# A change to a kernel

A Trainium2 kernel in Tile. Each change is traced through the code before it is run; then its result is given, and at the end why.

## The inputs

From the reference program:

~~~python
D_MODEL = 1024
BATCH = 1
SEQ = 512
DEPTH = 1
GRID_W = 64
CTX_LEN = 256
EPS = 1e-6
MLA_HEADS = 4
MLA_Q_LORA = 256
MLA_KV_LORA = 128
MLA_NOPE = 128
MLA_ROPE = 64
MLA_V = 128
MLA_WIDTH = MLA_HEADS * MLA_V
ROPE_BASE = 10000.0
ATTN_BLOCK = 128
HG_HEADS = 4
HG_K = 128
HG_V = 64
HG_WIDTH = HG_HEADS * HG_V
HG_CHUNK = 64
FN_GROUPS = 4
FN_GROUP_DIM = 64
FN_WIDTH = FN_GROUPS * FN_GROUP_DIM
MIX_WIDTH = MLA_WIDTH + HG_WIDTH + FN_WIDTH
FFN_HIDDEN = -(-8 * D_MODEL // (3 * 256)) * 256
O_CQ = 0
O_CKV = O_CQ + MLA_Q_LORA
O_KR = O_CKV + MLA_KV_LORA
O_HQ = O_KR + MLA_ROPE
O_HFF = O_HQ + HG_HEADS * HG_K
O_HFB = O_HFF + HG_HEADS * HG_K
O_HI = O_HFB + HG_HEADS * HG_K
O_HG = O_HI + HG_WIDTH
O_FN = O_HG + HG_WIDTH
IN_WIDTH = O_FN + FN_WIDTH
DEPTH_2 = 2
D_FF = 4 * D_MODEL
NORM_EPS = 1e-6
N_EVEN = (DEPTH_2 + 1) // 2
N_ODD = DEPTH_2 // 2
GDN_HEADS = 8
GDN_HEAD_DIM = 64
GDN_WIDTH = GDN_HEADS * GDN_HEAD_DIM
GDN_CONV = 4
GDN_CHUNK = 64
SC_CONV = 3
NSA_HEADS = 16
def setup_inputs(seed=0):
    out = dict(first_inputs(seed))
    for name, value in second_inputs(seed + 1).items():
        if name != "x":
            out[name + "_2"] = value
    return out
def setup_inputs(seed=0):
    import zlib
    import numpy as np
    out = dict(_drawn_inputs(seed))
    spreads = {}
    factors = {'norm1_g': 4.46,
     'q_norm_g': 8.0,
     'kv_norm_g': 8.0,
     'hg_norm_g': 7.572,
     'mix_norm_2': 38.477,
     'mlp_norm_2': 200.0,
     'final_norm_2': 190.141,
     'ev_o_norm_2': 200.0,
     'od_cmp_pos_2': 200.0,
     'norm2_g': 8.0,
     'od_cmp_k_w1_2': 23.272,
     'od_cmp_k_w2_2': 23.176,
     'od_w_in_2': 8.0,
     'od_cmp_v_w1_2': 8.0,
     'od_cmp_v_w2_2': 8.0,
     'od_w_out_2': 8.0}
    for name, (base, spread) in spreads.items():
        noise = np.random.default_rng([zlib.crc32(name.encode()), seed]).standard_normal(out[name].shape)
        drawn = base * np.exp(spread * noise) if base else spread * noise
        out[name] = jnp.asarray(drawn.astype(out[name].dtype))
    for name, factor in factors.items():
        out[name] = (out[name] * factor).astype(out[name].dtype)
    return out
~~~

## The kernel

This version passes the check below. Parts that the changes do not touch are left out, as marked.

~~~python
# ... lines 1 to 5 stand in the diff
from concourse import mybir
F32 = mybir.dt.float32
F32R = mybir.dt.float32r
U32 = mybir.dt.uint32
I32 = mybir.dt.int32
AF = mybir.ActivationFunctionType
OP = mybir.AluOpType
AX = mybir.AxisListType
PSUM = bass.MemoryType.PSUM
D = 1024
T = 512
# ... lines 17 to 42 left out
NCST = _cst_cols()
NCST2 = _cst2_cols()
TAB = ["mcos", "msin"]
class Body:
    def __init__(self, tc, I, O, dbg=None, stop=None):
        self.tc, self.nc, self.I, self.O = tc, tc.nc, I, O
        self.dbg = dbg or {}
        self.stop = stop
        self.side, self.ticks, self.done = [], 1, set()
    def pool(self, name, bufs, **k):
        return self.es.enter_context(self.tc.tile_pool(name=name, bufs=bufs, reuse_waits="tile", **k))
    def tags(self, **k):
        for n, bufs in k.items():
            self.pools[n] = self.pool(n, bufs)
    def psum(self, **k):
        for n, bufs in k.items():
            self.pools[n] = self.pool(n, bufs, space=PSUM)
    def t(self, tag, shape, dtype=F32, name=None):
        return self.pools[tag].tile(list(shape), dtype, name=name or tag, tag=tag)
    def sm(self, shape, dtype=F32, name="sm"):
        return self.psm_.tile(shape, dtype, name=name, tag="sm")
    def bank(self, shape=(128, 512), name="bk", tag="b"):
        return self.pools[tag].tile(list(shape), F32, name=name, tag=tag)
    def bank2(self, shape=(128, 1024), name="bb"):
        return self.pools["bb"].tile(list(shape), F32, name=name, tag="bb")
    def debug(self, name, ap, dst=None):
        if name in self.dbg:
            d = self.O[name] if dst is None else dst(self.O[name])
            self.nc.sync.dma_start(d, ap)
    def split(self, hi, lo, src):
        self.nc.scalar.copy(hi, src)
        self.nc.vector.tensor_tensor(lo, src, hi.bitcast(F32), OP.subtract)
    def wload(self, name, idx, kt, w, eng=None):
        nc = self.nc
        n = kt * w
        self.tick()
        raw = self.praw.tile([128, n], F32, name="raw", tag="raw")
        nc.sync.dma_start(raw, self.I[name][idx])
        hi = self.phi.tile([128, n], F32R, name="whi", tag="whi")
        lo = self.plo.tile([128, n], F32R, name="wlo", tag="wlo")
        nc.scalar.copy(hi, raw)
        (eng or nc.vector).tensor_tensor(lo, raw, hi.bitcast(F32), OP.subtract)
        return hi.rearrange("p (k w) -> p k w", k=kt), lo.rearrange("p (k w) -> p k w", k=kt)
    def tick(self):
        for _ in range(self.ticks):
            if self.side:
                self.side.pop(0)()
# ... lines 90 to 94 left out
    def fmg(self, out, W, c0, cn, h, cols=slice(None)):
        wh, wl = W
        kt = wh.shape[1]
        for k in range(kt):
            self.mm3(out, wh[:, k, c0:c0 + cn], wl[:, k, c0:c0 + cn], h[0](k)[:, cols], h[1](k)[:, cols],
                     k == 0, k == kt - 1)
            yield
    def fm(self, *a, **k):
# ... lines 103 to 109 stand in the diff
            try:
                d = next(e[1])
                e[0] = d if isinstance(d, str) else n + d
            except StopIteration:
                self.lights.remove(e)
        def force():
            light(next(e for e in self.lights if due(e, True)))
        with self.tc.manual_schedule(engines={mybir.EngineType.PE}):
            for need in heavy:
                n += 1
                for e in list(self.lights):
                    if due(e):
                        light(e)
                while need and need not in self.done:
# ... lines 124 to 135 stand in the diff
        nc = self.nc
        nc.vector.tensor_scalar(v, ss, 1.0 / n, 1e-6, op0=OP.mult, op1=OP.add)
        nc.vector.tensor_scalar(r.bitcast(I32), v.bitcast(I32), -0.5, float(0x5f3759df), op0=OP.mult, op1=OP.add)
        for _ in range(3):
            nc.vector.tensor_tensor(a, r, r, OP.mult)
# ... lines 141 to 143 left out
    def rsq_sm(self, ss, n, w):
        t = self.prs.tile([128, 3, 8], F32, name="rs", tag="rs")
        return self.rsq(ss, n, *[t[:, i, :w] for i in range(3)])
    def by_token(self, out, sq, n=1, sel=None):
        w = sq(0).shape[1] // 128
        sel = self.ones[:, 0:1] if sel is None else sel
# ... lines 150 to 154 left out
    def spread(self, out, r, D, lhs=None):
        w = r.shape[1]
        lhs = self.ones if lhs is None else lhs
        self.nc.vector.tensor_tensor(D.rearrange("p (t i) -> p t i", t=w), self.ident[:, None, :].to_broadcast([128, w, 128]),
                                     r[:, :, None].to_broadcast([128, w, 128]), OP.mult)
# ... lines 160 to 162 left out
    def vcol(self, n, i=None):
        v, (o, w) = (self.vec, VEC[n]) if n in VEC else (self.vec2, VEC2[n])
        return v[:, o:o + w] if i is None else v[:, o + i:o + i + 1]
    def phase(self):
        st = ExitStack()
        self.es = st
        return st
    def run(self):
        with ExitStack() as es:
            self.es = es
            self.pools = {}
            self.pc = self.pool("cst", 1)
# ... lines 175 to 177 left out
            self.psm_ = self.pool("sm", 12)
            self.prs = self.pool("rs", 2)
            self.tags(s=12, w=5)
            for ph in (self.block1, self.ffn1, self.gdn, self.mlp0, self.nsa, self.mlp1):
                if ph == self.ffn1:
                    self.pn = self.pool("pn", 1)
                    cst2 = self.pn.tile([128, NCST2], F32, name="cst2")
                    self.nc.sync.dma_start(cst2, self.I["cst2"])
                    self.vec2 = self.pn.tile([128, NV2], F32, name="vec2")
# ... lines 187 to 192 stand in the diff
                    return
    def block1(self):
        self.tags(hp0=3, hp1=3, hw0=4, hw1=4, st0=3, st1=3, fc=2, V=2, o=4)
        self.p1 = self.pool("p1", 1)
        outer = self.es
        with self.phase():
            self.psum(b=2, hb0=1, hb1=1, bb=2)
            self.block1_in(self.start())
        with self.phase():
            self.psum(b=2, bb=3)
# ... lines 203 to 205 left out
    def mod_piece(self, pm, g, k, half):
        nc = self.nc
        raw = self.praw.tile([128, 1024], F32, name="raw", tag="raw")
        c = g * 2048 + half * 1024
        nc.sync.dma_start(raw, self.I["w_mod"][k * 128:(k + 1) * 128, c:c + 1024])
        for j in range(2):
            q = 32 * (2 * half + j)
            nc.tensor.matmul(pm[q:q + 32, :], self.cs[:, k, :], raw[:, j * 512:(j + 1) * 512], start=k == 0, stop=k == 7)
    def mod_turn(self, pm, g):
        nc = self.nc
        sm = self.t("w", [128, 512], name="mods")
        nc.vector.tensor_copy(sm, pm)
        pt = self.bank((128, 4, 128), name="pmt")
# ... lines 219 to 225 left out
    def start(self):
        nc, I = self.nc, self.I
        self.vec = self.pc.tile([128, NV], F32, name="vec")
        nc.sync.dma_start(self.vec, I["vec"])
        xt, ct = [self.t("s", [128, 4, 512]) for _ in range(2)], self.t("s", [128, 8, 256])
# ... lines 231 to 234 left out
        self.cs = self.p1.tile([128, 8, 32], F32, name="cs")
# ... lines 236 to 240 left out
        self.ident = c("ident")
# ... lines 242 to 277 left out
        G = self.p1.tile([128, 8, 2], F32, name="G1")
# ... lines 279 to 297 left out
    def block1_in(self, modulate_ctx):
# ... lines 299 to 302 left out
        def gates(d, blk):
            F, FC = self.t("s", [128, 4, 4, 128], name="F"), self.t("fc", [128, 2, 4, 128])
            for m in range(4):
                W = self.wload("w_in", blk + m, 8, 128)
# ... lines 307 to 312 left out
        def project(blk, h, evac):
            W = self.wload("w_in", blk, 8, 128)
            z = self.bank(name="z")
            self.fm(z, W, 0, 128, h)
            evac(z)
# ... lines 318 to 322 left out
        def token_major(blk, n, evac):
            W = [self.wload("w_tm", blk + i, 4, 256) for i in range(2)]
            for t in range(n):
                z = self.bank(name="zt")[:, :256]
                for i in range(2):
                    self.tm(z, W[i], self.hx if t < 4 else self.hc, slice((t % 4) * 128, (t % 4) * 128 + 128),
                            k0=4 * i, last=i == 1)
                evac(t, z)
        def latent():
            t = self.t("s", [128, 2, 768], name="ckv")
            self.ckv, self.kr = t[:, 0], t[:, 1]
            for m, dst in ((0, self.ckv), (1, self.kr)):
                W = self.wload("w_in", 12 + m, 8, 128)
# ... lines 336 to 367 left out
    def hg_levels(self, d, KB, QA, F, n, score):
# ... lines 369 to 372 left out
        for l in range(7):
# ... lines 374 to 377 left out
            nb = n * 64 // m
# ... lines 379 to 394 left out
        pt = self.bank((128, 4, 128), name="kbt", tag=f"hb{d}")
        for h in range(4):
            nc.tensor.transpose(pt[:, h], KBc[:, h], self.ident)
        kt = self.t(f"hw{d}", [128, 4, 128], name="kt")
# ... lines 399 to 415 left out
        S = None
        for c in ((0, 1), (1, 0))[d]:
            S = self.hg_advance(d, KC[:, c], self.V(4 + c), Tt[:, c], S)
        F, Q = flat(F4), flat(self.Q)
# ... lines 420 to 487 left out
        cat = self.t("s", [128, 2, 2, 512], F32R, name="cat")
# ... lines 489 to 525 left out
        W = self.wload("w_fourier", 0, 2, 256)
        cat = self.t("s", [128, 2, 2, 512], F32R, name="cat")
# ... lines 528 to 539 left out
    def mla_prepare(self):
# ... lines 541 to 547 left out
        ss = self.bank2(name="ss")
# ... lines 549 to 562 left out
        KS = self.t("s", [128, 2, 768], F32R, name="KS")
        KS = [KS[:, 0], KS[:, 1]]
        self.split(KS[0], KS[1], self.kr)
        q = [lambda k: qn[:, 0, k], lambda k: qn[:, 1, k]]
        W = self.wload("w_uqr", 0, 2, 256)
        QS = self.t("s", [128, 4, 512], F32R, name="QS")
# ... lines 569 to 579 left out
        self.kvn, self.qn, self.KS, self.QS = kvn, q, KS, QS
    def mla(self):
        nc = self.nc
        kvn, q, KS, QS = self.kvn, self.qn, self.KS, self.QS
        W = self.wload("w_ukv", 0, 1, 1024)
# ... lines 585 to 592 left out
        def head(h):
            K = self.t("s", [128, 2, 768], F32R, name="KN")
# ... lines 595 to 601 left out
            QN = QNs[-1][:, h % 2]
# ... lines 603 to 607 left out
        for h in range(4):
            if h % 2 == 0:
                cat = self.t("s", [128, 2, 2, 512], F32R, name="cat")
                self.cat_at.append([cat[:, 0], cat[:, 1]])
            K, QN = nxt
# ... lines 613 to 615 left out
    def mla_head(self, h, K, KS, QN, QS, mV, ohi, olo):
        nc = self.nc
        scale = 1.0 / math.sqrt(192.0)
        for qt in range(4):
            t = slice(qt * 128, qt * 128 + 128)
            S = self.bank2(name="S")
# ... lines 622 to 628 left out
            P = self.t("hp0", [128, 768], name="P")
# ... lines 630 to 632 left out
            pt = S.rearrange("p (j t) -> p j t", j=8)
            for j in range(6):
                nc.tensor.transpose(pt[:, j], P[:, j * 128:(j + 1) * 128], self.ident)
            PT = self.t("hp1", [128, 6, 128], name="PTs")
# ... lines 637 to 641 left out
    def block1_out(self):
        nc = self.nc
        self.cat = [lambda k, i=i: (self.cat_at[k // 2][i] if k < 4 else (self.cat_hg, self.cat_fn)[k // 2 - 2][i])[:, k % 2]
                    for i in range(2)]
# ... lines 646 to 650 left out
        for m in range(8):
            W = self.wload("w_out", m, 8, 128)
# ... lines 653 to 657 left out
        ps = self.bank2(name="ss")[:, :512]
# ... lines 659 to 661 left out
        G = self.pc.tile([128, 8], F32, name="G2")
# ... lines 663 to 681 left out
    def mlp(self, groups, hidden, down, evac):
# ... lines 683 to 687 left out
        def go_down(c, hid):
            for q in range(4):
                W = self.wload(*down(c, q), 256)
# ... lines 691 to 702 left out
    def prenorm(self, k, acc):
# ... lines 704 to 706 left out
        nc.vector.scalar_tensor_tensor(self.h[1](k), x, g, self.h[0](k).bitcast(F32), op0=OP.mult, op1=OP.subtract)
        for a, s in acc:
            self.sumsq(a, x, k, 1.0 if s is None else s[:, k:k + 1])
    def nt(self, name):
        return self.pn.tile([128, 512], F32, name=name, tag=name)
    @property
    def rB(self):
        for _ in self.rB_steps():
            pass
        return self._rB
    def rB_steps(self):
        if callable(self._rB):
# ... lines 719 to 725 stand in the diff
            self.done.add("rB")
        self._rB = f
    def spread_sb(self, ps, r, name):
        self.spread(ps, r, self.nt("rv"))
        t = self.nt(name)
        self.nc.scalar.copy(t, ps)
        return t
    def ffn1(self):
        nc = self.nc
        self.psum(b=2, c=4, ss=2)
        acc = [self.nt("acc"), self.nt("rv")]
        g = self.pc.tile([128, 8], F32, name="G3")
        nc.vector.tensor_tensor(g, self.vcol("fng"), self.vcol("mixn")[:, :8], OP.mult)
        groups = [[20, 21]] + [list(range(i, i + 4)) for i in range(0, 20, 4)]
        def hidden(j, hi, lo):
            z = [self.bank(name="gu", tag="c") for _ in range(2)]
            if j == groups[0][0]:
                W = [self.wload("w_gu", 2 * j + i, 8, 128) for i in range(2)]
# ... lines 744 to 746 left out
            else:
                for i in range(2):
                    self.fm(z[i], self.wload("w_gu", 2 * j + i, 8, 128), 0, 128, self.h)
# ... lines 750 to 761 left out
        def f():
            ps = self.bank(name="ss", tag="g")
            s0, s1 = self.by_token(ps, lambda k: acc[0]), self.by_token(ps[:, 4:], lambda k: acc[1])
            r = self.rsq_sm(s0, D, 4)
            v = self.sm([128, 4])
            nc.vector.tensor_tensor(v, r, r, OP.mult)
            nc.vector.tensor_tensor(v, v, s1, OP.mult)
            rB = self.rsq_sm(v, D, 4)
            nc.vector.tensor_tensor(rB, rB, r, OP.mult)
            yield 8
            self._rB = self.spread_sb(ps, rB, "rB")
            self.done.add("rB")
            yield "f2"
            ps = self.bank(name="rs", tag="g")
            self.spread(ps, r, self.t("w", [128, 512], name="rv"))
            rx = self.nt("acc")
            nc.scalar.copy(rx, ps)
            for k in range(8):
                nc.vector.scalar_tensor_tensor(self.x(k), self.x(k), self.vcol("fng", k), rx, op0=OP.mult, op1=OP.mult)
        self._rB = f
    def gdn(self):
        nc = self.nc
        self.tags(cv=2, p=8, t2=5, l=5, S=1)
        self.psum(b=2, g=3, sc=2, lv=1)
        self.pv = self.pool("vv", 1)
        self.wq, self.half, self.ke, self.cb, self.cat = [], [], [], [], []
        def heavy():
            yield from self.front_first()
            for n in "z0 z1 f1 z2 f2 z3 f3 s0 s1 s2 s3".split():
                yield from {"f": self.front, "z": self.silu_z, "s": self.short_conv}[n[0]](int(n[1]))
            self.done.add("h")
            yield "r0"
            self.cats = [lambda k, i=i: (self.cb[i] if k < 4 else self.cat[i])[:, k % 4] for i in range(2)]
            yield from self.mix_part("ev_out", self.cats)
# ... lines 796 to 812 left out
    def mix_part(self, w, c):
        for m in range(8):
            z = self.bank(name="z")
            yield from self.fmg(z, self.wload(w, m, 6, 128), 0, 128, c)
            self.nc.vector.tensor_tensor(self.x(m), self.x(m), z, OP.add)
    def mix_out(self, w, c, layer, n=1):
        nc = self.nc
        acc = self.nt("acc")
        for m in range(8):
            if m % n == 0:
                W = self.wload(*w(m))
            z = self.bank(name="z")
            self.fm(z, W, m % n * 128, 128, c)
            nc.vector.tensor_tensor(self.x(m), self.x(m), z, OP.add)
            self.debug(f"x2m_{layer}", self.x(m), lambda o: o[:, m])
            if m == 0:
                self.gains(self.vcol("mlpn")[:, 8 * layer:8 * layer + 8])
            self.prenorm(m, [(acc, None)])
        self.norm_of(acc)
    def sv(self, n, name):
        return self.pv.tile([128, n], F32, name=name, tag=name)
    def narrow(self, name, w, out, tag="b"):
        nc = self.nc
        raw = self.praw.tile([128, 8, w], F32, name="raw", tag="raw")
        nc.sync.dma_start(raw, self.I[name][0].rearrange("p (k w) -> p k w", k=8))
        W = self.phi.tile([128, 8, 2, w], F32R, name="whi", tag="whi")
        self.split(W[:, :, 0], W[:, :, 1], raw)
        z = self.bank(name="zn", tag=tag)[:2 * w]
        for k in range(8):
            for i in range(2):
                nc.tensor.matmul(z, W[:, k].rearrange("p i w -> p (i w)"), self.h[i](k), start=k + i == 0, stop=k + i == 8)
            yield 1
        yield "rB"
        t = self.t("w", [128, 512], name="nw")[:2 * w]
        nc.vector.tensor_tensor(t, z, self.rB[:2 * w], OP.mult)
        yield 2
        pt = self.bank((128, 4, 128), name="nt", tag=tag)
        for k in range(4):
            nc.tensor.transpose(pt[:, k, :2 * w], t[:, k * 128:(k + 1) * 128], self.ident[:2 * w, :2 * w])
        c = out.shape[2]
        nc.scalar.copy(out, pt[:, :, :c])
        nc.vector.tensor_tensor(out, out, pt[:, :, w:w + c], OP.add)
# ... lines 855 to 868 left out
        nc.scalar.activation(e, e, AF.Exp, scale=-1.0)
# ... lines 870 to 912 left out
    def spawn(self, g):
        self.lights.append([0, g])
# ... lines 915 to 960 left out
        def turn(src, n="tr"):
            pt = self.bank(name=n, tag="g")
            for t in range(4):
                c = slice(t * 128, t * 128 + 128)
                nc.tensor.transpose(pt[:, c], src[:, c], self.ident)
            return pt
        ss = self.sv(16, f"ss{p % 2}").rearrange("p (i c) -> p i c", i=2)
# ... lines 968 to 985 left out
        kb, qs, qg = [self.t("t2", [128, 512], name=n) for n in ("kb", "qs", "qg")]
# ... lines 987 to 995 left out
        pt = turn(qg)
# ... lines 997 to 1028 left out
        MC, Y, X, V = L
# ... lines 1030 to 1056 left out
        ps = self.bank((128, 16, 32), name="lv", tag="lv")
# ... lines 1058 to 1066 left out
        ps = self.bank((128, 16, 32), name="lv", tag="lv")
# ... lines 1068 to 1080 left out
    def scan(self, hf):
# ... lines 1082 to 1087 left out
        kn, U, Y, A = tok(KN), tok(VB), MT.rearrange("p b (a t i) -> p b a t i", a=2, t=4),             AT.rearrange("p b (a t i) -> p b a t i", a=2, t=4)
# ... lines 1089 to 1115 left out
        O = tok(MT)
        S = self.t("S", [128, 2, 2, 64])
        nc.gpsimd.memset(S, 0.0)
        for c in range(8):
# ... lines 1120 to 1127 left out
            if c < 7:
                su = self.bank((128, 2, 64), name="su", tag="sc")
# ... lines 1130 to 1158 left out
    def readout(self, hf):
        nc = self.nc
        O = self.half[hf][2]
        ss = self.sv(16, f"os{hf}")
# ... lines 1163 to 1171 left out
        for pr in range(2):
# ... lines 1173 to 1175 left out
            pt = self.bank(name="oT", tag="g")
# ... lines 1177 to 1205 left out
    def mlp2(self, layer, finish):
        nc = self.nc
        def hidden(j, hi, lo):
            W = self.wload("w_up", 32 * layer + j, 8, 128)
# ... lines 1210 to 1221 left out
    def mlp0(self):
        self.psum(b=2, c=5)
        acc = []
        def finish(m):
            self.debug("x2_1", self.x(m), lambda o: o[:, m])
            if m == 0:
                acc.append(self.nt("acc"))
                self.gains(self.vcol("mixn")[:, 8:])
            self.prenorm(m, [(acc[0], None)])
        self.mlp2(0, finish)
        self.norm_of(acc[0])
    def mlp1(self):
        nc = self.nc
        self.psum(b=2, c=5)
        self.tags(out=2)
        acc = []
        def finish(m):
            x = self.x(m)
            if m == 0:
                acc.append(self.nt("acc"))
            self.sumsq(acc[0], x, m)
            nc.scalar.activation(x, x, AF.Copy, scale=self.vcol("fn2", m))
        self.mlp2(1, finish)
        ss = self.bank((128, 4), name="ss")
        r = self.rsq_sm(self.by_token(ss, lambda k: acc[0]), D, 4)
        for t in range(4):
            o = self.t("out", [128, 1024])
            for i in range(2):
                pt = self.bank((128, 4, 128), name="xt", tag="c")
                for k in range(4):
                    nc.tensor.transpose(pt[:, k], self.x(4 * i + k)[:, t * 128:(t + 1) * 128], self.ident)
                d = o[:, 512 * i:512 * i + 512]
                src = pt.rearrange("p k c -> p (k c)")
                if i:
                    nc.scalar.activation(d, src, AF.Copy, scale=r[:, t:t + 1])
                else:
                    nc.vector.tensor_scalar(d, src, r[:, t:t + 1], None, op0=OP.mult)
# ... lines 1259 to 1266 stand in the diff
        self.c3 = lambda n: c3[:, CST3[n][0]:CST3[n][0] + CST3[n][1]]
# ... lines 1268 to 1364 stand in the diff
    def nsa_rope(self, x):
        nc = self.nc
        y, t = [self.t("w", [128, 512], name=n) for n in ("ry", "rt")]
        nc.vector.stream_shuffle(y, x, [i ^ 8 if i < 16 else i for i in range(32)])
        nc.gpsimd.tensor_tensor(t, x, self.tab[:, 0], OP.mult)
        nc.gpsimd.tensor_tensor(y, y, self.tab[:, 1], OP.mult)
        nc.vector.tensor_tensor(t, t, y, OP.add)
        return t
    def nsa_query(self, x):
        nc = self.nc
        t = self.nsa_rope(x)
        Q = []
        for a in range(2):
            q = self.t("qs", [128, 512], F32R, name="QS")
            r, o = slice(64 * a, 64 * a + 64), slice(64 - 64 * a, 128 - 64 * a)
            nc.scalar.copy(q[r], t[r])
            nc.vector.tensor_tensor(q[o], t[r], q[r].bitcast(F32), OP.subtract)
            Q.append(q)
# ... lines 1383 to 1395 stand in the diff
        self.KC = self.sv(128, "KC").rearrange("p (g n) -> p g n", g=4)
        self.VC = self.sv(256, "VC").rearrange("p (g d) -> p g d", g=4)
        for i in range(2):
            pm = [self.bank((128, 4, 31), name="hid", tag="S") for _ in range(2)]
            for q in range(4):
                w1 = self.praw.tile([128, 4, 256], F32, name="w1", tag="raw")
                nc.sync.dma_start(w1, self.I["w_c1"][4 * i + q].rearrange("p (k c) -> p k c", k=4))
                for k in range(4):
                    j = 4 * q + k
                    x = self.t("w", [128, 4, 31], name="blk")
# ... lines 1406 to 1496 stand in the diff
        W = W[:, order]
    K, N = W.shape
    out = []
    for k0 in range(0, K, kt * 128):
        for n0 in range(0, N, w):
            out.append(W[k0:k0 + kt * 128, n0:n0 + w].reshape(kt, 128, w).transpose(1, 0, 2).reshape(128, kt * w))
    return np.ascontiguousarray(np.stack(out))
def _constants(np):
    c, c2 = np.zeros((128, NCST), np.float32), np.zeros((128, NCST2), np.float32)
    def put(n, a):
        d, (o, w) = (c, CST[n]) if n in CST else (c2, CST2[n])
        d[:, o:o + w] = a.reshape(128, -1)
    p = np.arange(128)
    put("ident", np.eye(128))
# ... lines 1511 to 1516 left out
        same = s // (2 * b) == t // (2 * b)
# ... lines 1518 to 1532 left out
    rows, col = np.repeat(np.arange(8), 64), np.tile(np.arange(64), 8)
# ... lines 1534 to 1552 left out
    nrope = np.zeros((128, 2, 512), np.float32)
# ... lines 1554 to 1559 left out
def arrays(inp):
    import numpy as np
    g = lambda n: np.asarray(inp[n])
    fm = lambda a: np.asarray(a).reshape(-1, 128).T
    A = dict(_constants(np))
# ... lines 1565 to 1596 left out
    A["w_tm"] = np.concatenate([_blocks(np, w[:, n:n + 256], kt=4) for n in (HI, FN)])
    A["w_fourier"] = _blocks(np, g("w_fourier")[0], kt=2)
    uq = np.arange(768).reshape(4, 192)
    A["w_uqn"] = _blocks(np, g("w_uq")[0], list(uq[:, :128].ravel()), kt=2, w=512)
    A["w_uqr"] = _blocks(np, g("w_uq")[0], list(uq[:, 128:].ravel()), kt=2, w=256)
    ukv = np.arange(1024).reshape(4, 256)
    A["w_ukv"] = _blocks(np, g("w_ukv")[0], list(ukv[:, :128].ravel()) + list(ukv[:, 128:].ravel()), kt=1, w=1024)
    A["w_out"] = _blocks(np, g("w_out")[0], w=128)
    gu = np.arange(2 * FF1).reshape(2, -1, 128).transpose(1, 0, 2).ravel()
    A["w_gu"] = _blocks(np, g("w_gate_up")[0], gu, w=128)
    A["w_down"] = _blocks(np, g("w_down")[0][:2560], kt=4)
    A["w_down_t"] = _blocks(np, g("w_down")[0][2560:], kt=2)
# ... lines 1609 to 1611 left out
    A["w_ev"] = _blocks(np, w, order, w=128)
    A["w_ab"] = _blocks(np, np.concatenate([w[:, 2048:2064], np.zeros((D, 16), np.float32)], 1), w=32)
    A["w_up"] = np.concatenate([_blocks(np, a, w=128) for a in g("w_up_2")])
    A["w_down_2"] = np.concatenate([_blocks(np, a, kt=4) for a in g("w_down_2")])
    w2 = g("od_w_in_2")[0]
    n = lambda i: r(1024 + 256 * i, 256)
    A["w_od"] = _blocks(np, w2, r(0, 1024) + n(0) + n(1) + n(2) + n(4), w=128)
    A["w_nv"] = np.concatenate([_blocks(np, w2, n(i), kt=4) for i in (3, 5)])
    A["w_gl"] = _blocks(np, np.concatenate([w2[:, 2560:], np.zeros((D, 16), np.float32)], 1), w=64)
# ... lines 1621 to 1627 stand in the diff
    return {k: np.ascontiguousarray(a) for k, a in A.items()}
def kernel(**inputs):
    import concourse.bacc as bacc
    from concourse.bass_utils import run_bass_kernel_spmd
    A = arrays(inputs)
    nc = bacc.Bacc("TRN2", target_bir_lowering=False, num_devices=1)
    I = {k: nc.dram_tensor("in_" + k, a.shape, mybir.dt.from_np(a.dtype), kind="ExternalInput").ap() for k, a in A.items()}
    O = {"o": nc.dram_tensor("out_o", (T, D), F32, kind="ExternalOutput").ap()}
    with tile.TileContext(nc, schedule_with_timeline_sim=True) as tc:
        Body(tc, I, O).run()
    r = run_bass_kernel_spmd(nc, [{"in_" + k: a for k, a in A.items()}], core_ids=[0])
    return r.results[0]["out_o"].reshape(1, T, D)
~~~

## The check

Each version is built for the chip and then run in the instruction-level simulator with its race detector on. The run must end, and the outputs must be finite and agree with the reference within bounds. A version can fail by a data race, a semaphore race, a deadlock, NaN or inf, wrong values, a read of memory that it has not written, or a refusal by the build. The simulator fills memory that was never written with NaN and refuses most reads of bytes that still belong to an earlier tile. Tile gives a tile its slot at its first write; tiles of one tag take their slots in the order in which the code first writes them, while other ready work may be reordered; a deadlock over slots is found when the kernel is built.

## Change 1, to the kernel above

~~~diff
--- before.py
+++ after.py
@@ -1,5 +1,4 @@
 import math
-DELAY, NP, NPT, NQ = 2, 4, 4, 5
 from contextlib import ExitStack
 import concourse.bass as bass
 import concourse.tile as tile
@@ -103,7 +102,7 @@
         for _ in self.fmg(*a, **k):
             pass
     def weave(self, heavy, lights):
-        n, self.lights = 0, [[0, g] for g in lights]
+        n, self.lights, self.done = 0, [[0, g] for g in lights], set()
         def due(e, force=False):
             return e[0] in self.done if isinstance(e[0], str) else force or e[0] <= n
         def light(e):
@@ -124,12 +123,17 @@
                     force()
             while self.lights:
                 force()
-    def tm(self, out, W, h, rows, cols=slice(None), k0=0, last=True):
+    def tm(self, *a, **k):
+        for _ in self.tmg(*a, **k):
+            pass
+    def tmg(self, out, W, h, rows, cols=slice(None), k0=0, last=True):
         wh, wl = W
         kt = wh.shape[1]
         for k in range(kt):
             self.mm3(out, h[0](k0 + k)[:, rows], h[1](k0 + k)[:, rows], wh[:, k, cols], wl[:, k, cols],
                      k0 + k == 0, last and k == kt - 1)
+            if k % 2:
+                yield
     def parts(self, hi, lo, n):
         return [lambda k: hi[k // n][:, k % n], lambda k: lo[k // n][:, k % n]]
     def rsq(self, ss, n, v, r, a):
@@ -187,6 +191,7 @@
                     self.nc.sync.dma_start(self.vec2, self.I["vec2"])
                     self.c = lambda n: cst2[:, CST2[n][0]:CST2[n][0] + CST2[n][1]]
                 with self.phase():
+                    self.pools.pop("pt", None)
                     ph()
                 self.es = es
                 if self.stop == ph.__name__:
@@ -719,7 +724,7 @@
             yield from self._rB()
     def norm_of(self, acc):
         def f():
-            ps = self.bank(name="ss")
+            ps = self.bank(name="ss", tag="pt" if "pt" in self.pools else "b")
             self.rt = self.rsq(self.by_token(ps, lambda k: acc), D, *[self.pn.tile([128, 4], F32, name=n, tag=n) for n in ("r4v", "r4", "r4a")])
             yield 5
             self._rB = self.spread_sb(ps, self.rt, "rB")
@@ -1259,8 +1264,8 @@
             nc.sync.dma_start(self.O["o"][t * 128:(t + 1) * 128, :], o)
     def nsa(self):
         nc = self.nc
-        self.tags(cat=3, P=NP, PT=NPT, q=2, qs=NQ, pc=1)
-        self.psum(S=5, b=2, o=1)
+        self.tags(cat=2, P=4, PT=3, q=2, qs=5, pc=2, o=2, ev=2)
+        self.psum(S=3, b=2, pt=2, ov=1)
         self.pv = self.pool("vv", 1)
         c3 = self.sv(384, "cst3")
         nc.sync.dma_start(c3, self.I["cst3"])
@@ -1268,97 +1273,164 @@
         self.mI = self.pv.tile([128, 2, 128], F32R, name="mI")
         nc.scalar.copy(self.mI[:, 0], self.ident)
         nc.scalar.copy(self.mI[:, 1], self.c3("causal"))
-        tab = self.t("s", [128, 2, 512], name="tab")
-        nc.sync.dma_start(tab, self.I["nrope"])
-        self.tab = tab
-        X = [self.t("s", [128, 4, 512], name="X2") for _ in range(2)]
-        for i in range(2):
-            for m in range(2):
-                t = self.nsa_proj(8 + 2 * i + m, None, "w", "S")
+        self.tab = self.t("s", [128, 2, 512], name="tab")
+        nc.sync.dma_start(self.tab, self.I["nrope"])
+        self.X = [self.t("s", [128, 4, 512], name="X2") for _ in range(2)]
+        self.VA = self.t("s", [128, 2, 4, 256], name="VA")
+        self.KS, self.X1, self.Q1, self.PcT, self.RG, self.cat = [], {}, {}, {}, {}, []
+        def project(p):
+            self.X1[p] = yield from self.nsa_proj(p, None, "q")
+            self.done.add(f"x{p}")
+            self.Q1[p] = self.nsa_query(self.X1[p])
+            self.done.add(f"q{p}")
+        def heavy():
+            yield from self.nsa_first()
+            self.r8 = self.nt("rv")
+            nc.vector.tensor_scalar(self.r8, self.rB, 0.125, None, op0=OP.mult)
+            yield from project(0)
+            yield from self.nsa_v(0)
+            yield from self.nsa_v(1)
+            yield from project(1)
+            for i in range(2):
+                yield from self.nsa_k(0, i)
+            for p in range(2, 6):
+                yield from project(p)
+            yield "cmp"
+            for i in range(2):
+                yield from self.nsa_k(1, i)
+            for p in range(6, 8):
+                yield from project(p)
+            self.done.add("h")
+            yield "cat5"
+            yield from self.mix_part("od_out", [lambda k, i=i: self.cat[k][:, i] for i in range(2)])
+        self.weave(heavy(), [self.nsa_gates(), self.compress(self.X), self.nsa_units()] + [self.nsa_blocks(g) for g in range(4)])
+        for k in range(8):
+            self.debug("nsa", self.cat[k][:, 0].bitcast(F32), lambda o: o[:, k])
+        self.mix_out(lambda m: ("od_out2", m // 2, 2, 256), [lambda k, i=i: self.cat[6 + k][:, i] for i in range(2)], 1, 2)
+    def nsa_first(self):
+        nc = self.nc
+        z = [self.bank(name="z", tag=t) for t in "bbSS"]
+        for i in range(4):
+            yield from self.fmg(z[i], self.wload("w_od", 8 + i, 8, 128), 0, 128, self.h)
+            if i == 0:
+                self.spawn(self.rB_steps())
+                continue
+            yield "rB"
+            for j in [0, 1] if i == 1 else [i]:
+                t = self.t("w", [128, 512], name="np")
+                nc.vector.tensor_tensor(t, z[j], self.rB, OP.mult)
                 for a in range(2):
-                    r, g = slice(64 * a, 64 * a + 64), 2 * m + a
-                    (nc.vector.tensor_copy if a else nc.scalar.copy)(X[i][:64, g], t[r])
-                    (nc.scalar.copy if a else nc.vector.tensor_copy)(X[i][64:, g, :511], t[r, 1:])
-        self.nsa_gates()
-        self.r8 = self.nt("rv")
-        nc.vector.tensor_scalar(self.r8, self.rB, 0.125, None, op0=OP.mult)
-        VA = self.VA = self.t("s", [128, 2, 4, 256], name="VA")
-        self.KS = []
-        def values(i):
-            W = [self.wload("w_nv", 2 * i + j, 4, 256) for j in range(2)]
-            for t in range(4):
-                z = self.bank(name="zv")[:, :256]
-                for j in range(2):
-                    self.tm(z, W[j], self.h, slice(t * 128, t * 128 + 128), k0=4 * j, last=j == 1)
-                nc.vector.tensor_scalar(VA[:, i, t], z, self.rt[:, t:t + 1], None, op0=OP.mult)
-        def keys(half, i):
-            if i == 0:
-                self.KS += [self.t("s", [128, 2, 2, 512], F32R, name="KS") for _ in range(2)]
-            t = self.nsa_rope(self.nsa_proj(12 + 2 * i + half, self.r8, "w"))
-            for a in range(2):
-                K = self.KS[2 * half + a]
-                r, o = slice(64 * a, 64 * a + 64), slice(64 - 64 * a, 128 - 64 * a)
-                hi, lo = K[:, 0, i], K[:, 1, i]
-                nc.scalar.copy(hi[r], t[r])
-                nc.scalar.copy(hi[o], t[r])
-                nc.vector.tensor_tensor(lo[r], t[r], hi[r].bitcast(F32), OP.subtract)
-                nc.vector.tensor_copy(lo[o], lo[r].bitcast(F32))
-        X1, Q1 = {}, {}
-        def project(p):
-            X1[p] = self.nsa_proj(p, None, "q", eng=nc.gpsimd)
-        def turn(p):
-            Q1[p] = self.nsa_query(X1[p])
-        pc = {}
-        def scores(g):
-            pc[g] = self.nsa_compressed(g, [X1[2 * g], X1[2 * g + 1]])
-        work = [[(project, 0), (turn, 0)], [(project, 1), (turn, 1)], [(values, 0)], [(keys, 0, 0)],
-                [(scores, 0), (keys, 0, 1)], [(values, 1)], [(keys, 1, 0)], [(keys, 1, 1)]]
-        for _ in self.compress(X):
-            for f, *a in work.pop(0):
-                f(*a)
-        PcT = {0: self.nsa_turned(pc[0])}
-        self.cat, O = [], {}
-        def first(g, j):
-            O[g, j] = self.bank(name="o", tag="o")
-            for a in range(2):
-                i = 2 * j + a
-                nc.tensor.matmul(O[g, j][64 * a:64 * a + 64], self.VC[32 * i:32 * i + 32, g], PcT[g][32 * i:32 * i + 32],
-                                 start=True, stop=False)
-        def last(g, j):
-            cat = self.t("cat" if g < 3 else "s", [128, 2, 2, 512], F32R, name="cat") if j == 0 else self.cats
-            self.cats = cat
-            self.cat.append(cat[:, j])
-            self.split(cat[:, j, 0], cat[:, j, 1], O.pop((g, j)))
-        def turned(g):
-            PcT[g] = self.nsa_turned(pc[g])
+                    X, r, g = self.X[j // 2], slice(64 * a, 64 * a + 64), 2 * (j % 2) + a
+                    (nc.vector.tensor_copy if a else nc.scalar.copy)(X[:64, g], t[r])
+                    (nc.scalar.copy if a else nc.vector.tensor_copy)(X[64:, g, :511], t[r, 1:])
+        self.done.add("X")
+    def nsa_v(self, i):
+        W = [self.wload("w_nv", 2 * i + j, 4, 256) for j in range(2)]
+        for t in range(4):
+            z = self.bank(name="zv")[:, :256]
+            for j in range(2):
+                yield from self.tmg(z, W[j], self.h, slice(t * 128, t * 128 + 128), k0=4 * j, last=j == 1)
+            self.nc.vector.tensor_scalar(self.VA[:, i, t], z, self.rt[:, t:t + 1], None, op0=OP.mult)
+    def nsa_k(self, half, i):
+        nc = self.nc
+        if i == 0:
+            self.KS += [self.t("s", [128, 2, 2, 512], F32R, name="KS") for _ in range(2)]
+        t = self.nsa_rope((yield from self.nsa_proj(12 + 2 * i + half, self.r8, "w")))
+        for a in range(2):
+            K = self.KS[2 * half + a]
+            r, o = slice(64 * a, 64 * a + 64), slice(64 - 64 * a, 128 - 64 * a)
+            hi, lo = K[:, 0, i], K[:, 1, i]
+            nc.scalar.copy(hi[r], t[r])
+            nc.scalar.copy(hi[o], t[r])
+            nc.vector.tensor_tensor(lo[r], t[r], hi[r].bitcast(F32), OP.subtract)
+            nc.vector.tensor_copy(lo[o], lo[r].bitcast(F32))
+        self.done.add(f"k{half}{i}")
+    def nsa_blocks(self, g):
+        for n in (f"x{2 * g + 1}", "cmp0", "gates"):
+            yield n
+        P = yield from self.nsa_compressed(g, [self.X1[2 * g], self.X1[2 * g + 1]])
+        yield 10
+        self.PcT[g] = self.nsa_turned(P)
+        self.done.add(f"b{g}")
+    def nsa_units(self):
+        nc = self.nc
         units = [(g, j, qt, a, u) for g in range(4) for j in range(2) for qt in range(4) for a in range(2)
                  for u in ([(0, 1)] if qt < 2 else [(0,), (1,)])]
-        ahead = {(0, 1): [(project, 0)], (0, 3): [(project, 1)], (1, 1): [(scores, None)], (1, 2): [(turn, 0)],
-                 (1, 3): [(turned, None), (turn, 1)]}
-        late = []
-        def finish():
-            (g, j, qt, a, u), st = late.pop(0)
-            if (qt, a) == (0, 0):
-                first(g, j)
-            self.nsa_values(g, a, qt, u, st, O[g, j])
-            if (qt, a, u) == (3, 1, (1,)):
-                last(g, j)
-        for n, (g, j, qt, a, u) in enumerate(units):
-            late.append((units[n], self.nsa_unit(g, 4 * g + 2 * j + a, qt, u, Q1[2 * g + j][a])))
-            if len(late) > DELAY:
-                finish()
-            if g < 3 and a == 1 and u[-1] == 1:
-                for f, k in ahead.get((j, qt), []):
-                    f(g + 1 if k is None else 2 * g + 2 + k)
-        while late:
-            finish()
-        for k in range(8):
-            self.debug("nsa", self.cat[k][:, 0].bitcast(F32), lambda o: o[:, k])
-        self.mix_out(lambda m: ("od_out", m, 8, 128), [lambda k, i=i: self.cat[k][:, i] for i in range(2)], 1)
+        P, PT, todo = {}, {}, []
+        def scores(n):
+            g, j, qt, a, u = units[n]
+            if (qt, a, u[0]) == (0, 0, 0):
+                self.su = self.sv(16, f"su{j}").rearrange("p (t a i) -> p t a i", t=4, a=2)
+            P[n] = self.nsa_unit(g, qt, u, self.Q1[2 * g + j][a], self.su[:, qt, a])
+            if (a, u[-1]) == (1, 1):
+                h = 4 * g + 2 * j
+                nc.vector.reciprocal(self.su[:, qt], self.su[:, qt])
+                nc.vector.tensor_tensor(self.RG[g][:, qt, 2 * j:2 * j + 2, 1:], self.su[:, qt], self.G[:, qt, h:h + 2, 1:], OP.mult)
+        def turn(n):
+            _, _, qt, a, u = units[n]
+            pt = self.bank((128, 4, 128), name="pt", tag="pt")
+            PT[n] = self.t("PT", [128, 4, 128])
+            p, m = P.pop(n), qt + 1
+            for x in range(len(u)):
+                for k in range(m):
+                    nc.tensor.transpose(pt[:, x * m + k], p[:, x, k * 128:(k + 1) * 128], self.ident)
+            nb = len(u) * m
+            (nc.vector.tensor_copy if n % 2 else nc.scalar.copy)(PT[n][:, :nb], pt[:, :nb])
+        def values(n):
+            g, j, qt, a, u = units[n]
+            if (a, u[0]) == (0, 0):
+                self.ov = self.bank((128, 2, 3, 64), name="ov", tag="ov")
+            if u[0] == 0:
+                r = slice(64 * j + 32 * a, 64 * j + 32 * a + 32)
+                nc.tensor.matmul(self.ov[:, a, 0], self.PcT[g][r, qt * 128:qt * 128 + 128], self.VC[r, g], start=True, stop=True)
+            o, p = self.ov, PT.pop(n)
+            for x, i in enumerate(u):
+                for k in range(qt + 1):
+                    nc.tensor.matmul(o[:, a, 1 + i], p[:, x * (qt + 1) + k], self.VA[:, i, k, g * 64:g * 64 + 64], start=k == 0, stop=k == qt)
+            if (a, u[-1]) == (1, 1):
+                if qt == 0:
+                    self.to = self.t("o", [128, 4, 2, 64], name="to")
+                to, t = self.to, self.t("ev", [128, 2, 3, 64])
+                nc.vector.tensor_tensor(t, o, self.RG[g][:, qt, 2 * j:2 * j + 2, :, None].to_broadcast([128, 2, 3, 64]), OP.mult)
+                nc.gpsimd.tensor_tensor(to[:, qt], t[:, :, 0], t[:, :, 1], OP.add)
+                nc.gpsimd.tensor_tensor(to[:, qt], to[:, qt], t[:, :, 2], OP.add)
+                if qt == 3:
+                    todo.append((n + 4, g, j, to))
+        def out(g, j, to):
+            if j == 0:
+                self.ct = self.t("cat" if g < 2 else "s", [128, 2, 2, 512], F32R, name="cat")
+            pt = self.bank((128, 4, 128), name="pt", tag="pt")
+            for t in range(4):
+                nc.tensor.transpose(pt[:, t], to[:, t].rearrange("p a d -> p (a d)"), self.ident)
+            c = self.ct[:, j]
+            self.cat.append(c)
+            self.split(c[:, 0], c[:, 1], pt.rearrange("p t q -> p (t q)"))
+            self.done.add(f"cat{2 * g + j}")
+        def ready(n):
+            if n < len(units):
+                g, j = units[n][:2]
+                for x in (f"k{g // 2}1", f"q{2 * g + j}", f"b{g}"):
+                    if x not in self.done:
+                        yield x
+                scores(n)
+        for n in range(3):
+            yield from ready(n)
+            yield 1
+        for n in range(len(units) + 1):
+            if n < len(units):
+                turn(n)
+            if n:
+                values(n - 1)
+            yield from ready(n + 3)
+            while todo and (todo[0][0] <= n or n == len(units)):
+                if todo[0][1] == 2 and "h" not in self.done:
+                    yield "h"
+                out(*todo.pop(0)[1:])
+            yield 1
     def nsa_proj(self, blk, r, tag, bank="b", eng=None):
         W = self.wload("w_od", blk, 8, 128, eng)
         z = self.bank(name="z", tag=bank)
-        self.fm(z, W, 0, 128, self.h)
+        yield from self.fmg(z, W, 0, 128, self.h)
         t = self.t(tag, [128, 512], name="np")
         self.nc.vector.tensor_tensor(t, z, self.rB if r is None else r, OP.mult)
         return t
@@ -1383,13 +1455,15 @@
         return Q
     def nsa_gates(self):
         nc = self.nc
+        yield 10
         G = self.sv(192, "G").rearrange("p (t c) -> p t c", t=4)
-        for _ in self.narrow("w_gl", 64, G):
-            pass
+        yield from self.narrow("w_gl", 64, G, "pt")
         nc.scalar.activation(G, G, AF.Sigmoid)
         self.G = G.rearrange("p t (h b) -> p t h b", b=3)
+        self.done.add("gates")
     def compress(self, X):
         nc = self.nc
+        yield "X"
         w2 = self.t("pc", [128, 384], name="w2")
         nc.sync.dma_start(w2, self.I["w_c2"])
         w2k, w2v = w2[:, :256].rearrange("p (k c) -> p k c", k=2), w2[:, 256:].rearrange("p (k c) -> p k c", k=2)
@@ -1406,91 +1480,72 @@
                     nc.vector.tensor_scalar(x, X[i][:, :, 2 * j:2 * j + 481:16], self.vcol("cpos", j), None, op0=OP.add)
                     for m in range(2):
                         nc.tensor.matmul(pm[m], w1[:, k, m * 128:m * 128 + 128], x, start=j == 0, stop=j == 15)
-                yield
+                    yield 1
             H = self.t("w", [128, 2, 4, 32], name="hid")
             nc.gpsimd.memset(H, 0.0)
             for m in range(2):
                 nc.scalar.activation(H[:, m, :, :31], pm[m], AF.Silu)
-            ps = self.bank((128, 4, 128), name="c2")
+            yield 3
+            ps = self.bank((128, 4, 128), name="c2", tag="pt")
             if i == 0:
                 for m in range(2):
                     nc.tensor.matmul(ps[:, 0], w2k[:, m], H[:, m].rearrange("p g n -> p (g n)"), start=m == 0, stop=m == 1)
                 nc.scalar.activation(self.KC, ps[:, 0].rearrange("p (g n) -> p g n", g=4), AF.Copy, scale=0.125)
+                self.done.add("cmp0")
             else:
                 for j in range(4):
                     for g in range(4):
                         for m in range(2):
                             nc.tensor.matmul(ps[32 * j:32 * j + 32, g, :64], H[:, m, g], w2v[:, m], start=m == 0, stop=m == 1)
                 nc.scalar.copy(self.VC, ps[:, :, :64])
+        self.done.add("cmp")
     def nsa_compressed(self, g, cur):
         nc = self.nc
         P = self.t("w", [128, 4, 4, 32], name="Pc")
         mask = lambda n, h: self.c3(n).rearrange("p (t n) -> p t n", t=4)[:, :, None, :].to_broadcast([128, 4, h, 32])
         for a in range(2):
             r = slice(64 * a, 64 * a + 64)
-            ps = self.bank((128, 4, 2, 32), name="cs")
+            ps = self.bank((128, 4, 2, 32), name="cs", tag="pt")
             for j in range(2):
                 for t in range(4):
                     nc.tensor.matmul(ps[:, t, j], cur[j][r, t * 128:(t + 1) * 128], self.KC[r, g], start=True, stop=True)
             nc.vector.tensor_tensor(P.rearrange("p t (j a) n -> p t j a n", a=2)[:, :, :, a], ps, mask("cmask", 2), OP.min)
+            yield 1
         m = self.sv(64, "cm").rearrange("p (i c) -> p i c", i=4)
+        RG = self.RG[g] = self.sv(48, f"RG{g % 2}").rearrange("p (t h b) -> p t h b", t=4, h=4)
         P3 = P.rearrange("p t h n -> p (t h) n")
-        b = lambda a: a[:, :, None].to_broadcast([128, 16, 32])
         nc.vector.tensor_reduce(m[:, 0], P3, axis=AX.X, op=OP.max, negate=True)
-        nc.vector.tensor_tensor(P3, P3, b(m[:, 0]), OP.add)
+        nc.vector.tensor_tensor(P3, P3, m[:, 0, :, None].to_broadcast([128, 16, 32]), OP.add)
         nc.scalar.activation(P3, P3, AF.Exp)
         nc.vector.tensor_tensor(P, P, mask("cvalid", 4), OP.mult)
         nc.vector.reduce_sum(m[:, 1], P3, AX.X)
         nc.vector.tensor_scalar(m[:, 1], m[:, 1], 1e-30, None, op0=OP.max)
         nc.vector.reciprocal(m[:, 2], m[:, 1])
-        t4 = lambda a: a.rearrange("p (t h) -> p t h", t=4)
-        nc.vector.tensor_tensor(t4(m[:, 3]), t4(m[:, 2]), self.G[:, :, 4 * g:4 * g + 4, 0], OP.mult)
-        nc.vector.tensor_tensor(P3, P3, b(m[:, 3]), OP.mult)
+        nc.vector.tensor_tensor(RG[:, :, :, 0], m[:, 2].rearrange("p (t h) -> p t h", t=4), self.G[:, :, 4 * g:4 * g + 4, 0], OP.mult)
         return P
     def nsa_turned(self, P):
         nc = self.nc
-        pt = self.bank((128, 4, 128), name="ct")
+        pt = self.bank((128, 4, 128), name="ct", tag="pt")
         for t in range(4):
             nc.tensor.transpose(pt[:, t], P[:, t].rearrange("p h n -> p (h n)"), self.ident)
         T = self.t("pc", [128, 512], name="PcT")
         nc.scalar.copy(T, pt.rearrange("p t q -> p (t q)"))
         return T
-    def nsa_unit(self, g, h, qt, u, Q):
+    def nsa_unit(self, g, qt, u, Q, su):
         nc = self.nc
         n, w = 128 * (qt + 1), len(u)
         t = slice(128 * qt, n)
-        m = self.sm([128, 4, 2], name="nm")
+        m = self.sm([128, 2], name="nm")
         S = self.bank((128, w, 512 // w), name="S", tag="S")
         for x, i in enumerate(u):
             for j in range(2):
                 nc.tensor.matmul(S[:, x, :n], Q[:, t], self.KS[g][:, j, i, :n], start=j == 0, stop=False)
             nc.tensor.matmul(S[:, x, t], self.mI[:, 0], self.mI[:, 1], start=False, stop=True)
-        us = slice(u[0], u[-1] + 1)
-        nc.vector.tensor_reduce(m[:, 0, us], S[:, :, :n], axis=AX.X, op=OP.max, negate=True)
+        nc.vector.tensor_reduce(m[:, :w], S[:, :, :n], axis=AX.X, op=OP.max, negate=True)
         P = self.t("P", [128, w, 512 // w])
         for x, i in enumerate(u):
-            nc.scalar.activation(P[:, x, :n], S[:, x, :n], AF.Exp, bias=m[:, 0, i:i + 1], accum_out=m[:, 1, i:i + 1])
-        nc.vector.reciprocal(m[:, 2, us], m[:, 1, us])
-        nc.vector.tensor_tensor(m[:, 3, us], m[:, 2, us], self.G[:, qt, h, 1:3][:, us], OP.mult)
-        for x, i in enumerate(u):
-            if i == 0:
-                nc.vector.tensor_scalar(P[:, x, :n], P[:, x, :n], m[:, 3, i:i + 1], None, op0=OP.mult)
-            else:
-                nc.gpsimd.tensor_tensor(P[:, x, :n], P[:, x, :n], m[:, 3, i:i + 1].to_broadcast([128, n]), OP.mult)
+            nc.scalar.activation(P[:, x, :n], S[:, x, :n], AF.Exp, bias=m[:, x:x + 1], accum_out=su[:, i:i + 1])
         return P
-    def nsa_values(self, g, a, qt, u, P, o):
-        nc = self.nc
-        pt = self.bank((128, 4, 128), name="pt")
-        PT = self.t("PT", [128, 4, 128])
-        blocks = [(x, i, k) for x, i in enumerate(u) for k in range(qt + 1)]
-        for y, (x, i, k) in enumerate(blocks):
-            nc.tensor.transpose(pt[:, y], P[:, x, k * 128:(k + 1) * 128], self.ident)
-        nb = len(blocks)
-        (nc.vector.tensor_copy if qt == 2 else nc.scalar.copy)(PT[:, :nb], pt[:, :nb])
-        r, t = slice(64 * a, 64 * a + 64), slice(128 * qt, 128 * qt + 128)
-        for y, (x, i, k) in enumerate(blocks):
-            nc.tensor.matmul(o[r, t], self.VA[:, i, k, g * 64:g * 64 + 64], PT[:, y], start=False,
-                             stop=qt == 3 and i == 1 and k == 3)
 def _blocks(np, W, order=None, kt=8, w=256):
     W = np.asarray(W)
     if order is not None:
@@ -1621,7 +1676,9 @@
     A["w_c1"] = np.concatenate([_blocks(np, g(f"od_cmp_{c}_w1_2")[0], kt=4) for c in "kv"])
     k2, v2 = (g(f"od_cmp_{c}_w2_2")[0] for c in "kv")
     A["w_c2"] = np.concatenate([_blocks(np, np.concatenate([k2, k2], 1), kt=2, w=128)[0], _blocks(np, v2, kt=2, w=64)[0]], 1)
-    A["od_out"] = _blocks(np, g("od_w_out_2")[0], w=128)
+    w = g("od_w_out_2")[0]
+    A["od_out"] = _blocks(np, w[:768], kt=6, w=128)
+    A["od_out2"] = _blocks(np, w[768:], kt=2)
     w = g("ev_w_out_2")[0]
     A["ev_out"] = _blocks(np, np.concatenate([w[512:], w[:256]]), kt=6, w=128)
     A["ev_out2"] = _blocks(np, w[256:512], kt=2)
~~~

### Trace

1. Hunks in order.
- The constants line goes; the values of `NP` and `NQ` become literals.
- `weave` resets `self.done`.
- `tm` wraps the generator `tmg`.
- `run` pops pool "pt" before each phase.
- `norm_of` takes its bank from "pt" if present.
- `nsa`: SBUF tags cat=2, P=4, PT=3, q=2, qs=5, pc=2, o=2, ev=2; PSUM S=3, b=2, pt=2, ov=1.
- The `nsa` body becomes `heavy` plus lights; new `nsa_first`, `nsa_v`, `nsa_k`, `nsa_blocks`, `nsa_units`.
- `nsa_proj` becomes a generator.
- `nsa_gates` and `compress` yield, use "pt" and set names.
- `nsa_compressed` writes `RG[..., 0]` and no longer scales P.
- `nsa_unit` sums into `su`; `nsa_values` goes.
- `od_out` splits into 768 rows (kt=6) and `od_out2` (kt=2, w=256).

2. Space. PSUM is 3+2+2+1 = 8 banks, as before; `ov` is 1536 bytes, one bank. SBUF per partition: cat loses 8 KiB, PT loses 2, pc gains 2, o gains 4, ev gains 3, `su` and `RG` add about 0.5. The net is a fall of about 0.5 KiB.

3. `nsa_first`. z0 and z1 are "b", z2 and z3 are "S". After i=0, `rB_steps` is spawned; its `ss` bank is "pt", so it needs no "b" slot. At i=1, `yield "rB"` forces it, since `done` was reset; both z0 and z1 are then evacuated. `X[j // 2]` with `g = 2 * (j % 2) + a` matches the old i, m. Column 511 of `X[64:]` stays unwritten; `compress` reads at most column 30+480 = 510.

4. Can `force` find nothing due? Initial lights are due at n=1: gates goes to 11, compress waits on "X", units on "k01", blocks on `x1`, `x3`, `x5`, `x7`. At "rB" the forced lights are gates, then `rB_steps`. Gates reaches `yield "rB"` inside `narrow` holding one "pt" bank, and `ss` holds the other. `ss` is freed by `spread_sb`, which needs no further bank. At "cmp", compress has integer delays. At "cat5", "h" is set and every k, q and x name is done. No dead end appears.

5. Slots of "S". `compress` holds both `pm` banks over 16 yields, leaving one. `nsa_units` starts after "k01" and "b0"; "b0" needs only "cmp0", so units can overlap the i=1 pass. Each `S` tile is released by its own Exp, which needs `sm`, `su` and a "P" slot, so one bank suffices.

6. Is `self.VC` written before `values(0)` reads it? `ready` tests k, q and b, not "cmp". Counting heavy yields: `nsa_first` gives 32+3 = 35, so "X" is set at n=36. `project(0)` adds 8 (43), `nsa_v` 16 each (75), `project(1)` 8 (83), `nsa_k` 16 (99), so "k01" is set near n=100. Compress starts at 36, spends 16 ticks plus 3, sets "cmp0" near 55, and writes VC near 75. VC is traced about 25 ticks before the first unit.

7. Tag "q", 2 slots. `X1[0]` and `X1[1]` are read by `nsa_compressed(0)` near n=84 to 88. `X1[2]` is written near 108, `X1[3]` near 116, and blocks(1) reads both by about 120. `X1[4]` is written near 124, later than those reads. Blocks(2) reads near 132 to 136; `X1[6]` comes near 157. Each reuse follows its readers.

8. Tag "qs", 5 slots, two per `project`. Q0 and Q1 take four. A pair (g, j) has 2+2+4+4 = 12 units, one per tick. Units start near n=100: scores(0..2) by 102, then scores(n+3) at tick about 103+n. `Q1[0][0]` is last read by units 8 and 9, near ticks 108 and 109; `Q1[0][1]` by units 10 and 11, near 110 and 111.
`project(2)` yields at n=100 to 107, and its tail runs before n=108. There `Q1[2][0]` takes the fifth slot, and `Q1[2][1]` needs the slot of `Q1[0][0]`, whose last readers are traced one or two ticks later. Its first write is `nc.scalar.copy(q[r], t[r])`, which waits on TensorE matmuls of units 8 and 9.

9. Does that wait close a cycle? `manual_schedule` names only PE. TensorE order after the tail: `project(3)` k=0, turn(5), values(4), scores(8), k=1, turn(6), values(5), scores(9). These need Exp for earlier units, PT copies, and the hi copy in `wload`. None needs `Q1[2][1]`, and none writes tag "qs". ScalarE work may be reordered around the waiting copy, so this is a delay only.

10. Later trips. `project(3)` ends at 116 and needs two slots: `Q1[0][1]` (free at 111) and `Q1[1][0]`, last read by unit 21 near tick 121. `project(4)` ends at 124: `Q1[1][1]` (unit 23, near 123) and `Q1[2][0]` (unit 33, near 133). `project(5)` ends at 132: `Q1[2][1]` (135) and `Q1[3][0]` (unit 45, near 145). The lag grows to 13 ticks.

11. What is held during the lag? `t` from `nsa_rope`, tag "w" with 5 slots, stays live until both q tiles are written. The t of p=4 is held from 124 to about 133; the t of p=5 from 132 to about 145. Other "w" writes in that window: at 132 `np` is "q", and `ry`, `rt` of p=5 and `Pc` of group 2 appear. `nsa_k(1, 0)` ends near 141 with `np`, `ry`, `rt`. Live then: rt5, possibly `Pc` until `nsa_turned` near 146, and those three, which makes 5. `Pc` of group 1 is turned near 130. The count fits exactly, and `nsa_k(1, 1)` comes near 149, when rt5 is free.

12. Tag "pc", 2 slots. `w2` is free at 75. `PcT0` (near 97) and `PcT1` (near 130) fit; `PcT0` is last read near tick 127. `PcT2` at 146 takes that slot. `PcT3` near 180 takes the slot of `PcT1`, free near 151. No cycle.

13. `RG{g % 2}`, one slot each. RG of group 2 is first written near 136; group 0 is last read in values(23) near 127. Group 3 is written near 170, and group 1 ends near 151. Columns 1: are written in `scores` at `(a, u[-1]) == (1, 1)`, four ticks before `values` reads them. `su[:, qt]` has all four entries by then.

14. PSUM `ov`. Each group opens with `start`, finishes before the next opens, and uses its own columns; data of closed groups stays. All six slices are written before the VectorE read. A concern remains: `ov[:, a, 0]` uses a 32-row tile at partition 64j+32a, next to full-row matmuls in the same bank. The Trainium skill, "PSUM — Partial Sum Buffer", states that different row tiles may not write one bank at once, measured for row tiles of one tiling mode. Between the a=0 and a=1 32-row matmuls stand full-row matmuls. For a=0, those fill `o[:, 0, 1 + i]` and occupy all rows. The old `first` also put two row tiles in one bank, but on different quadrants; here all 128 partitions are shared, and only queue order guards them. The same page says matmuls start and complete in program order, and no two 32-row tiles are adjacent.

15. Tag "s", 12 slots. In use: tab, X twice (free at 75), VA, KS four, cat twice, plus the residual and h tiles, whose lines are left out. `out` for g=2 waits for "h". `mix_part` uses cat0..5 at kt=6; `mix_out` indexes `od_out2[m // 2]` at column `m % 2 * 128`. Both agree with the host blocks. GpSimd adds touch SBUF only.

16. No fault is certain. The slot waits of steps 10 and 11 resolve with no spare. The riskiest new access is the 32-row `matmul(self.ov[:, a, 0], ...)`, separated from the next row tile by the full-row `matmul(o[:, a, 1 + i], ...)`. A bank conflict report there, then a build deadlock over "qs" or "w", are the likeliest failures. The forecast is a pass.

Verdict before the run: it passes the check (chance of passing: 57 in 100).

### Result

The version failed with a data race.

~~~text
PsumBankConflict: PSUM bank conflict (core 0): PE WRITE(ov_13863) and the earlier PE WRITE(ov_13863) both use PSUM bank 7, partitions 0-31, and nothing orders them: the earlier instruction is PE instruction #9073 and engine PE is only synchronized with PE instructions through #9061. PSUM collision: two Tensor Engine matmuls from different row tiles (stationary operands at SBUF partitions 0 and 32, tiling mode 32x128) write the same PSUM bank quadrant (partitions 0-127 and 0-127) without ordering. The PE array runs different row tiles of one tiling mode concurrently; on trn2 this is NRT error 1004 (PSUM_COLLISION) at 4 or more fp32 columns per matmul and silently wrong sums at 1-2 columns.
Prior Instruction I-13864 :  PE Matmult out=[dt.float32@ov_13863_set:[[384, 128], [1, 64]]] in=[dt.float32@VC_13137_set:[[256, 32], [1, 64]], dt.float32@PcT_13757_set:[[512, 32], [1, 128]]] start_tensor_calc=True stop_tensor_calc=True tile_size=(32, 128) tile_position=(0, 0) 
Current Instruction I-13885 :  PE Matmult out=[dt.float32@ov_13863_set+192:[[384, 128], [1, 64]]] in=[dt.float32@VC_13137_set+8192:[[256, 32], [1, 64]], dt.float32@PcT_13757_set+16384:[[512, 32], [1, 128]]] start_tensor_calc=True stop_tensor_calc=True tile_size=(32, 128) tile_position=(32, 0) 
~~~

## Trying a fix

Step 14 names this hazard but wrongly trusts queue order: I-13864 (a=0, row 0) and I-13885 (a=1, row 32) write bank 7 through one `ov` tile, unordered beyond #9061. One 64-row matmul per `ov`, against block-diagonal `VC`, removes the second row tile; no bank is spare for splitting `ov`.

~~~diff
--- before.py
+++ after.py
@@ -1381,7 +1381,6 @@
             if (a, u[0]) == (0, 0):
                 self.ov = self.bank((128, 2, 3, 64), name="ov", tag="ov")
-            if u[0] == 0:
-                r = slice(64 * j + 32 * a, 64 * j + 32 * a + 32)
-                nc.tensor.matmul(self.ov[:, a, 0], self.PcT[g][r, qt * 128:qt * 128 + 128], self.VC[r, g], start=True, stop=True)
+                r = slice(64 * j, 64 * j + 64)
+                nc.tensor.matmul(self.ov[:, :, 0], self.PcT[g][r, qt * 128:qt * 128 + 128], self.VC[r, g], start=True, stop=True)
             o, p = self.ov, PT.pop(n)
             for x, i in enumerate(u):
@@ -1469,5 +1468,6 @@
         w2k, w2v = w2[:, :256].rearrange("p (k c) -> p k c", k=2), w2[:, 256:].rearrange("p (k c) -> p k c", k=2)
         self.KC = self.sv(128, "KC").rearrange("p (g n) -> p g n", g=4)
-        self.VC = self.sv(256, "VC").rearrange("p (g d) -> p g d", g=4)
+        self.VC = self.sv(512, "VC").rearrange("p (g a d) -> p g a d", g=4, a=2)
+        nc.gpsimd.memset(self.VC, 0.0)
         for i in range(2):
             pm = [self.bank((128, 4, 31), name="hid", tag="S") for _ in range(2)]
@@ -1498,5 +1498,7 @@
                         for m in range(2):
                             nc.tensor.matmul(ps[32 * j:32 * j + 32, g, :64], H[:, m, g], w2v[:, m], start=m == 0, stop=m == 1)
-                nc.scalar.copy(self.VC, ps[:, :, :64])
+                for h in range(4):
+                    r = slice(32 * h, 32 * h + 32)
+                    nc.scalar.copy(self.VC[r, :, h % 2], ps[r, :, :64])
         self.done.add("cmp")
     def nsa_compressed(self, g, cur):
~~~

Within one `ov` tile only one row tile remains; the next `j` uses rows 64 to 127, but its tile waits for VectorE to read the old one. Zeros in `VC` keep the two heads apart, and both slices are written before the other groups. `VC` grows by 1 KiB per partition, about 0.5 KiB above the older kernel's total, whose margin is not printed. That, or a fault later in the run, is the main risk; a pass is likelier. Chance of passing: 77 in 100.

The patched version passed the check.

The patch cures the fault: each `ov` gets one 64-row matmul, and the zeros in `VC` replace the second row tile, with no wait added between the matmuls. It gives up the separate a=1 write. "only one row tile remains" counts only matmuls of less than full height; full-row matmuls, which are of another tiling mode, still write that tile. The build accepted the larger `VC`; the patched version was not run on a chip. The printed code shows no further place to mend.

## Why change 1 failed

The rule comes from the message and from the Trainium skill, "PSUM — Partial Sum Buffer": different row tiles of one tiling mode that write one bank × quadrant need software synchronisation, and a real overlap at four or more fp32 columns, as here, gives status 1004 on trn2. Before the change, `first` also put two row tiles in one bank, but wrote `O[g, j][64 * a:64 * a + 64]`, so their output quadrants were disjoint.

The trace in hindsight. Step 16 named a bank conflict report as one of the likeliest failures and still forecast a pass. Its ground, taken over from step 14, was that matmuls start and complete in program order with a full-row one in between. Ordered starts and ends do not exclude overlap, and it was assumed without support that `matmul(o[:, a, 1 + i], ...)` acts as a fence. The page that step 14 cited asks for synchronisation. The printed code has no read of `o` by another engine before `(a, u[-1]) == (1, 1)`, and the message shows PE synchronised with itself only through #9061, so no wait between the two values of `a` covered the first write.

The second suspicion, a deadlock over "qs" or "w", did not occur: the failing version built, and the patched version leaves those lines unchanged and passes. The recounts of steps 2, 6 and 8 hold.

Three smaller errors did no harm. In steps 3 and 4 nothing is forced at "rB": `rB_steps` first runs at n=9 and, after its `yield 5`, sets the name at n=14, before `heavy` asks for it at n=17. In step 5 units cannot overlap the i=1 pass: "b0" also waits for "x1" and "gates", and "x1" is set near n=84, after `VC` near 75. Steps 10 to 13 missed that `ready(24)` waits for "b1", set at about n=130, so units 24 to 47 run about seven ticks later than counted, and `rt5` is still held when `nsa_k(1, 1)` ends.

To carry over. When a change makes matmuls of one tiling mode, with stationary operands in different row tiles, write the same PSUM bank, compare their output quadrants. If they share one, look for a real wait between them; queue order and full-row matmuls in between did not satisfy the check here.
